# A change to a kernel

A Trainium2 kernel in Tile for eight cores. Each change is traced through the code before it is run; then its result is given, and at the end why.

## The inputs

From the reference program:

~~~python
D_MODEL = 1024
BATCH = 1
SEQ = 512
DEPTH = 2
CHUNK = 64
N_MIXERS = 2
N_CONV_LAYERS = (DEPTH + 1) // 2
N_SSD_LAYERS = DEPTH // 2
N_MOD = 6
EPS = 1e-6
SC_WIDTH = 3
M_EXPAND = 2
M_D_INNER = M_EXPAND * D_MODEL
M_HEAD_DIM = 64
M_N_HEADS = M_D_INNER // M_HEAD_DIM
M_N_GROUPS = 8
M_HEADS_PER_GROUP = M_N_HEADS // M_N_GROUPS
M_D_STATE = 128
M_CONV_WIDTH = 4
M_CONV_DIM = M_D_INNER + 2 * M_N_GROUPS * M_D_STATE
M_IN_DIM = M_D_INNER + M_CONV_DIM + M_N_HEADS
SSD_CHUNK = CHUNK
D_FF = -(-8 * D_MODEL // (3 * 256)) * 256
kernel_name = "hybrid_shortconv_ssd_streaming_trunk"
_drawn_inputs = setup_float32
def setup_float32(seed: int = 0) -> dict:
    key = jax.random.key(0)
    ks = jax.random.split(key, 20)
    f32 = jnp.float32
    nrm = lambda k, shape, scale: jax.random.normal(k, shape, f32) * scale
    dt_init = jnp.exp(jax.random.uniform(ks[11], (N_SSD_LAYERS, M_N_HEADS), f32,
                                         np.log(1e-3), np.log(1e-1)))
    return {
        "x": nrm(ks[0], (BATCH, SEQ, D_MODEL), 1.0),
        "c": nrm(ks[1], (BATCH, D_MODEL), 1.0),
        "ada_w": nrm(ks[2], (D_MODEL, DEPTH * N_MOD * D_MODEL), 0.5 * D_MODEL ** -0.5),
        "ada_b": nrm(ks[3], (DEPTH * N_MOD * D_MODEL,), 0.02),
        "norm_g": 1.0 + nrm(ks[4], (DEPTH, 4, D_MODEL), 0.02),
        "a_w_in": nrm(ks[5], (N_CONV_LAYERS, D_MODEL, 3 * D_MODEL), D_MODEL ** -0.5),
        "a_conv_w": nrm(ks[6], (N_CONV_LAYERS, SC_WIDTH, D_MODEL), SC_WIDTH ** -0.5),
        "a_w_out": nrm(ks[7], (N_CONV_LAYERS, D_MODEL, D_MODEL), D_MODEL ** -0.5),
        "m_w_in": nrm(ks[8], (N_SSD_LAYERS, D_MODEL, M_IN_DIM), D_MODEL ** -0.5),
        "m_conv_w": nrm(ks[9], (N_SSD_LAYERS, M_CONV_WIDTH, M_CONV_DIM), M_CONV_WIDTH ** -0.5),
        "m_conv_b": nrm(ks[10], (N_SSD_LAYERS, M_CONV_DIM), 0.02),
        "m_dt_bias": dt_init + jnp.log(-jnp.expm1(-dt_init)),
        "m_a_log": jnp.log(jax.random.uniform(ks[12], (N_SSD_LAYERS, M_N_HEADS), f32, 1.0, 16.0)),
        "m_d": 1.0 + nrm(ks[13], (N_SSD_LAYERS, M_N_HEADS), 0.1),
        "m_norm_g": 1.0 + nrm(ks[14], (N_SSD_LAYERS, M_D_INNER), 0.02),
        "m_w_out": nrm(ks[15], (N_SSD_LAYERS, M_D_INNER, D_MODEL), M_D_INNER ** -0.5),
        "f_w_in": nrm(ks[16], (DEPTH, D_MODEL, 2 * D_FF), D_MODEL ** -0.5),
        "f_w_out": nrm(ks[17], (DEPTH, D_FF, D_MODEL), D_FF ** -0.5),
    }
def setup_float32(seed=0):
    import zlib
    import numpy as np
    out = dict(_drawn_inputs(seed))
    spreads = {}
    factors = {'norm_g': 2.715, 'm_conv_b': 8.0, 'm_d': 28.264, 'm_norm_g': 42.831}
    for name, (base, spread) in spreads.items():
        noise = np.random.default_rng([zlib.crc32(name.encode()), seed]).standard_normal(out[name].shape)
        drawn = base * np.exp(spread * noise) if base else spread * noise
        out[name] = __import__('jax').numpy.asarray(drawn.astype(out[name].dtype))
    for name, factor in factors.items():
        out[name] = (out[name] * factor).astype(out[name].dtype)
    return out
def setup_inputs():
    return {k: jnp.asarray(v).astype(jnp.bfloat16) for k, v in setup_float32(0).items()}
~~~

## The kernel

This version passes the check below. Parts that the changes do not touch are left out, as marked.

~~~python
from concourse import mybir, bass
F32 = mybir.dt.float32
BF = mybir.dt.bfloat16
I32 = mybir.dt.int32
ALU = mybir.AluOpType
ACTF = mybir.ActivationFunctionType
AX = mybir.AxisListType
G8 = [list(range(8))]
ET = mybir.EngineType
CORES = ("core_a", "core_b", "hbm")
P = 128
T = 512
NPC = 2
PT = T // NPC
ST = PT // 8
CH = 128
NCH = PT // CH
FF = 352
EPS = 1e-6
def input_shard_spec():
    return {
        "c": (None, CORES),
        "ada_w": (CORES, None),
        "a_conv_w": (None, None, CORES),
        "a_w_out": (None, CORES, None),
        "m_dt_bias": (None, CORES),
        "m_a_log": (None, CORES),
        "m_d": (None, CORES),
        "m_norm_g": (None, CORES),
        "m_w_out": (None, CORES, None),
        "f_w_out": (None, CORES, None),
    }
class Op:
    def __init__(self, eng, dur, fn, lat, banks, ready, idx):
        self.eng, self.dur, self.fn, self.lat, self.banks, self.ready, self.idx = eng, dur, fn, lat, banks, ready, idx
        self.preds, self.succs, self.tail, self.uses = {}, [], 0.0, []
class Bank:
    def __init__(self):
        self.left, self.end, self.id = 0, 0.0, None
class Plan:
    def __init__(self):
        self.ops, self.writer, self.readers = [], {}, {}
    def op(self, eng, dur, rd, wr, fn, lat=0.0, banks=(), ready=0.0):
        o = Op(eng, dur, fn, lat, banks, ready, len(self.ops))
        self.ops.append(o)
        def dep(p, raw):
            if p is o:
                return
            d = 0.16 if p.eng != eng else (0.13 if raw and eng != "PE" else 0.0)
            if raw:
                d += p.lat
            o.preds[p] = max(o.preds.get(p, 0.0), d)
        for k in rd:
            if k in self.writer:
                dep(self.writer[k], True)
        for k in wr:
            if k in self.writer:
                dep(self.writer[k], True)
            for r in self.readers.get(k, ()):
                dep(r, False)
        for k in rd:
            self.readers.setdefault(k, []).append(o)
        for k in wr:
            self.writer[k] = o
            self.readers[k] = []
        for k in set(list(rd) + list(wr)):
            if isinstance(k, Bank):
                o.uses.append(k)
                k.left += 1
        return o
    def run(self, start, nbanks, busy, window=0.25):
        for o in self.ops:
            for p in o.preds:
                p.succs.append(o)
        for o in reversed(self.ops):
            o.tail = o.dur + max([s.preds[o] + s.tail for s in o.succs], default=0.0)
        wait = {o: len(o.preds) for o in self.ops}
        ready = {o: max(o.ready, start) for o in self.ops}
        cand = [o for o in self.ops if not wait[o]]
        free = {"PE": start, "ACT": start, "DVE": start, "POOL": start, "SP": start}
        pool = [(busy.get(i, start), i) for i in range(nbanks)]
        placed = 0
        while cand:
            best = None
            starts = []
            for o in cand:
                s = max(ready[o], free[o.eng])
                if o.banks:
                    if len(pool) < len(o.banks):
                        continue
                    pool.sort()
                    s = max(s, pool[len(o.banks) - 1][0])
                starts.append((s, o))
            assert starts, "no PSUM bank"
            s0, o0 = min(starts, key=lambda x: (x[0], -x[1].tail))
            s, o = max(((s, o) for s, o in starts if o.eng == o0.eng and s <= s0 + window), key=lambda x: (x[1].tail, -x[0]))
            cand.remove(o)
            for b in o.banks:
                b.id = pool.pop(0)[1]
            end = s + o.dur
            free[o.eng] = end
            o.fn()
            placed += 1
            for b in o.uses:
                b.left -= 1
                b.end = max(b.end, end)
                if not b.left:
                    pool.append((b.end + 0.16, b.id))
            for n in o.succs:
                ready[n] = max(ready[n], end + n.preds[o])
                wait[n] -= 1
                if not wait[n]:
                    cand.append(n)
        assert placed == len(self.ops), "cycle"
def kernel(tc, ins, outs):
    from contextlib import ExitStack
    nc = tc.nc
    out = outs[0]
    V, A, PE, PL, SP = nc.vector, nc.scalar, nc.tensor, nc.gpsimd, nc.sync
    with ExitStack() as es:
        es.enter_context(nc.allow_low_precision("bf16 matmul operands"))
        es.enter_context(nc.allow_non_contiguous_dma("small vectors"))
        const = es.enter_context(tc.tile_pool(name="const", bufs=1))
        wp = es.enter_context(tc.tile_pool(name="w", bufs=1))
        big = es.enter_context(tc.tile_pool(name="big", bufs=1))
        wk = es.enter_context(tc.tile_pool(name="wk", bufs=1))
        psum = es.enter_context(tc.tile_pool(name="psum", bufs=1, space=bass.MemoryType.PSUM))
        pbank = [psum.tile([P, 512], F32, name=f"bank{i}") for i in range(8)]
        def bank(i, dt=F32):
            return pbank[i][:] if dt == F32 else pbank[i][:].bitcast(dt)
        cvec = const.tile([P, 1], BF, name="cvec")
        v1 = const.tile([96, P], BF, name="v1")
        v2 = const.tile([96, P], BF, name="v2")
        with tc.manual_schedule(engines={ET.Activation}):
            A.dma_start(out=cvec[:], in_=ins["c"][0, :].rearrange("(p o) -> p o", o=1))
            A.preload_act_table_set("natural_log_exp_and_others")
            A.dma_start(out=v1[:], in_=ins["ada_b"][:].rearrange("(j q) -> j q", q=P))
            A.dma_start(out=v2[0:64, :], in_=ins["norm_g"][:, :, :].rearrange("i n (f q) -> (i n f) q", q=P))
            A.dma_start(out=v2[64:67, :], in_=ins["a_conv_w"][0, :, :])
        pid = SP.partition_id()
        queue = []
        depth = [4]
        mixing = [False]
        def load(out, in_):
            i = SP.dma_start(out=out, in_=in_)
            if len(queue) >= depth[0]:
                tc.add_manual_dep(i.ins, queue[-depth[0]].ins.name,
                                  mybir.DependencyInfo(mybir.DependencyClass.Sync, mybir.DependencyReason.DATA),
                                  reason="short load queue")
            queue.append(i)
            if mixing[0]:
                issue_small()
        smalls = []
        def small(out, in_):
            smalls.append((out, in_))
        def issue_small():
            if smalls:
                o, i = smalls.pop(0)
                SP.dma_start(out=o, in_=i)
# ... lines 160 to 166 left out
        cb0 = const.tile([1, 4, P], BF, name="cb0")
        small(cb0[0:1, 0:2, :],
                     ins["m_conv_b"][0:1, bass.ds(pid * 256, 256)].rearrange("o (j q) -> o j q", q=P))
        for k in range(2):
            small(cb0[0:1, 2 + k, :], ins["m_conv_b"][0:1, bass.ds(pid * P + 2048 + 1024 * k, P)])
        dtb = const.tile([P, 4], BF, name="dtb")
        small(dtb[:], ins["m_dt_bias"][0:1, :].to_broadcast([P, 4]))
        alog = const.tile([P, 4], BF, name="alog")
        small(alog[:], ins["m_a_log"][0:1, :].to_broadcast([P, 4]))
        dsk = const.tile([P, 2], BF, name="dsk")
        dv = ins["m_d"][0, :].rearrange("(b h) -> h b", h=2)
        for h in range(2):
            small(dsk[64 * h:64 * h + 64, :], dv[h:h + 1, :].to_broadcast([64, 2]))
        ada = wp.tile([P, 96, P], BF, name="ada", tag="sh1")
        adav = ins["ada_w"][:, :].rearrange("p (j q) -> p j q", q=P)
        def load_ada(lo, hi):
            for j in range(lo, hi, 8):
                load(ada[:, j:j + 8, :], adav[:, j:j + 8, :])
        xboth = wp.tile([P, 8, 1024], BF, name="xboth", tag="sh0")
        xin = xboth[:, 0:4, :]
        xn = xboth[:, 4:8, :]
        xv = ins["x"][0, :, :].rearrange("(k p) d -> p k d", p=P)
        load(xin[:, 0, :], xv[:, 0, :])
        load_ada(0, 8)
        load(xin[:, 1, :], xv[:, 1, :])
        load_ada(8, 16)
        load(xin[:, 2, :], xv[:, 2, :])
        load(xin[:, 3, :], xv[:, 3, :])
        wa = wp.tile([P, 8, 3, P], BF, name="wa")
        for b in (1, 2, 0):
            for kh in range(2):
                load(wa[:, 4 * kh:4 * kh + 4, b, :],
                             ins["a_w_in"][0, 512 * kh:512 * kh + 512, bass.ds(pid * P + b * 1024, P)].rearrange("(k p) q -> p k q", p=P))
        load_ada(16, 48)
        wao = wp.tile([P, 8, P], BF, name="wao")
        load(wao[:], ins["a_w_out"][0, :, :].rearrange("p (f q) -> p f q", q=P))
        xo = const.tile([ST * NPC, 1024], BF, name="xo")
        for q in range(NPC):
            load(xo[q * ST:(q + 1) * ST, :], ins["x"][0, bass.ds(pid * ST + q * PT, ST), :])
        wfi, wfo = [], []
        def load_ffn(i):
            w = wp.tile([P, 8, 2, FF], BF, name=f"wfi{i}")
            for kh in range(2):
                for b in range(2):
                    load(w[:, 4 * kh:4 * kh + 4, b, :],
                                 ins["f_w_in"][i, 512 * kh:512 * kh + 512, bass.ds(pid * FF + b * 2816, FF)].rearrange("(k p) q -> p k q", p=P))
            wo = wp.tile([P, 3, 1024], BF, name=f"wfo{i}")
            for k in range(2):
                load(wo[:, k, :], ins["f_w_out"][i, k * P:(k + 1) * P, :])
            load(wo[0:96, 2, :], ins["f_w_out"][i, 256:352, :])
            wfi.append(w)
            wfo.append(wo)
        load_ffn(0)
        mixing[0] = True
        depth[0] = 2
        load_ada(48, 96)
        wm = wp.tile([P, 8, 772], BF, name="wm")
        def wmcol(lo, n, off):
            for kh in range(2):
                load(wm[:, 4 * kh:4 * kh + 4, lo:lo + n],
                             ins["m_w_in"][0, 512 * kh:512 * kh + 512, bass.ds(off, n)].rearrange("(k p) q -> p k q", p=P))
        wmcol(512, 128, pid * 128 + 4096)
        wmcol(640, 128, pid * 128 + 5120)
        wmcol(768, 4, pid * 4 + 6144)
        wmcol(256, 256, pid * 256 + 2048)
        wmcol(0, 256, pid * 256)
        depth[0] = 1
        wmo = wp.tile([P, 2, 1024], BF, name="wmo")
        for k in range(2):
            load(wmo[:, k, :], ins["m_w_out"][0, k * P:(k + 1) * P, :])
        load_ffn(1)
        while smalls:
            issue_small()
        ident = const.tile([P, P], BF, name="ident")
        PL.memset(ident[:], 0.0)
        PL.affine_select(out=ident[:], in_=ident[:], compare_op=ALU.not_equal, fill=1.0, base=0,
                         pattern=[[-1, P]], channel_multiplier=1)
        ident8 = const.tile([P, P], BF, name="ident8")
        V.tensor_scalar(out=ident8[:], in0=ident[:], scalar1=0.125, scalar2=None, op0=ALU.mult)
        onesm = const.tile([P, P], BF, name="onesm")
        V.memset(onesm[:], 1.0 / 1024.0)
        onesf = const.tile([P, P], F32, name="onesf")
        V.memset(onesf[:], 1.0)
        onesr = const.tile([1, PT], BF, name="onesr")
        V.memset(onesr[:], 1.0)
        epsc = const.tile([P, 1], F32, name="epsc")
        V.memset(epsc[:], EPS)
        trif = const.tile([P, P], F32, name="trif")
        trib = const.tile([P, P], BF, name="trib")
        neg = const.tile([P, 4, P], BF, name="neg")
        def ssd_consts():
            PL.affine_select(out=trif[:], in_=onesf[:], compare_op=ALU.is_ge, fill=0.0, base=0,
                             pattern=[[1, P]], channel_multiplier=-1)
            PL.memset(neg[:], 0.0)
            for h in range(4):
                PL.affine_select(out=neg[:, h, :], in_=neg[:, h, :], compare_op=ALU.is_ge, fill=-1e30, base=0,
                                 pattern=[[1, P]], channel_multiplier=-1)
        def rsqrt(dst, ms, tmp):
            A.activation(out=tmp, in_=ms, func=ACTF.Ln, bias=epsc[:])
            A.activation(out=dst, in_=tmp, func=ACTF.Exp, scale=-0.5)
        def sigmoid(t, src):
            A.activation(out=t, in_=src, func=ACTF.Exp, scale=-1.0)
            A.activation(out=t, in_=t, func=ACTF.Ln, bias=1.0)
            A.activation(out=t, in_=t, func=ACTF.Exp, scale=-1.0)
        csg = const.tile([P, 1], F32, name="csg")
        with tc.high_priority():
            sigmoid(csg[:], cvec[:])
        sc = const.tile([P, 1], BF, name="sc")
        PL.tensor_tensor(out=sc[:], in0=csg[:], in1=cvec[:], op=ALU.mult)
        vt = const.tile([P, 192], F32, name="vt")
        modt = const.tile([P, 96], F32, name="modt")
        allps = {}
        def mod_dot(lo, hi, pm):
            PE.matmul(pm[:, 0:hi - lo], lhsT=v1[:], rhs=ident8[0:96, lo:hi], start=True, stop=False)
            for j in range(lo, hi):
                PE.matmul(pm[:, j - lo:j - lo + 1], lhsT=ada[:, j, :], rhs=sc[:], start=False, stop=j == hi - 1)
        def mod_share(lo, hi):
            n = hi - lo
            allps[lo] = const.tile([P, 8, n], F32, name=f"allp{lo}")
            with tc.collective(replica_groups=G8, shared_outs=[allps[lo][:]], sems=1, stream=f"m{lo}") as cc:
                inc = cc.remote_dma_broadcast_einops(allps[lo][:], parts[lo][:], remote_sem=cc.sems[0], repeat="R p f -> S p R f")
                cc.wait_inc(cc.sems[0], inc, acquire=[allps[lo][:]])
        parts = {lo: const.tile([P, hi - lo], F32, name=f"part{lo}") for lo, hi in ((0, 16), (16, 48), (48, 96))}
        def mod_fin(lo, hi):
            V.tensor_reduce(out=modt[:, lo:hi], in_=allps[lo][:].rearrange("p r j -> p j r"), axis=AX.X, op=ALU.add)
        def vec_transpose():
            pv = bank(1, BF)
            PE.transpose(pv[:, 0:67], v2[0:67, :], ident[0:67, 0:67])
            V.tensor_copy(vt[:, 96:163], pv[:, 0:67])
        Sv = const.tile([P, 4, 8], F32, name="Sv")
        Gv = const.tile([P, 4, 8], F32, name="Gv")
        def modj(L, k):
            return modt[:, (L * 3 + k) * 8:(L * 3 + k + 1) * 8]
        def ng(L, post):
            o = 96 + ((L // 2) * 4 + (L % 2) * 2 + post) * 8
            return vt[:, o:o + 8]
        def mod_pre(L):
            V.scalar_tensor_tensor(out=Sv[:, L, :], in0=modj(L, 1), scalar=1.0, in1=ng(L, 0), op0=ALU.add, op1=ALU.mult)
        def mod_post(L):
            V.tensor_tensor(out=Gv[:, L, :], in0=modj(L, 2), in1=ng(L, 1), op=ALU.mult)
        hfull = [big.tile([P, 8, 8, ST], BF, name=f"h{q}") for q in range(NPC)]
        xr = [big.tile([P, 8, ST], F32, name=f"xr{q}") for q in range(NPC)]
        dga = const.tile([P, 3, P], BF, name="dga")
        ssq = const.tile([P, 4], F32, name="ssq")
        rst = const.tile([P, 4], F32, name="rst")
        rlt = const.tile([P, 4], F32, name="rlt")
        def xhat(k):
            V.tensor_scalar(out=xn[:, k, :], in0=xin[:, k, :], scalar1=rst[:, k:k + 1], scalar2=None, op0=ALU.mult)
# ... lines 315 to 322 left out
        def first_h(q, f):
            o = hin[q][f // 4][:, f % 4, :]
            s = pts[q, f // 4][:, (f % 4) * 256:(f % 4 + 1) * 256]
            if f // 4:
                A.activation(out=o, in_=s, func=ACTF.Identity, scale=Sv[:, 0, f:f + 1], bias=modt[:, f:f + 1])
            else:
                V.tensor_scalar(out=o, in0=s, scalar1=Sv[:, 0, f:f + 1], scalar2=modt[:, f:f + 1],
                                op0=ALU.mult, op1=ALU.add)
        def sqa(k):
            A.activation(out=xn[:, k, :], in_=xin[:, k, :], func=ACTF.Square, scale=1.0 / 32.0, accum_out=ssq[:, k:k + 1])
        pts = {}
        hin = [[wk.tile([P, 4, PT], BF, name=f"hi{q}{fh}") for fh in range(2)] for q in range(NPC)]
        with tc.manual_schedule(engines={ET.Activation, ET.DVE, ET.PE}):
# ... lines 336 to 352 left out
            rsqrt(rst[:, 2:4], ssq[:, 2:4], rlt[:, 2:4])
        plan = Plan()
        op = plan.op
        COL = 0.00053
        def pv_(b, dt=F32):
            return bank(b.id, dt)
        ys = [wk.tile([P, 8, 8, ST], BF, name=f"ys{q}") for q in range(NPC)]
        ya = [wk.tile([P, 8, 8, ST], BF, name=f"ya{q}") for q in range(NPC)]
        held = []
        def y_partial(q, blocks):
            nb = len(blocks)
            bs = [Bank() for _ in range(4)]
            held.append(bs)
            passes = [list(range(nb))] if nb < 3 else [list(range(nb - 1)), [nb - 1]]
            def mm(fp, ps):
                for i in range(2):
                    for n in ps:
                        w, rhs, _ = blocks[n]
                        PE.matmul(pv_(bs[fp])[:, i * PT:(i + 1) * PT], lhsT=w(fp * 2 + i), rhs=rhs,
                                  start=n == 0 and i == 0, stop=n == nb - 1 and i == 1)
            def evac(fp):
                o = ys[q][:, :, 2 * fp:2 * fp + 2, :].rearrange("p r f t -> p f r t")
                i_ = pv_(bs[fp]).rearrange("p (f r t) -> p f r t", f=2, t=ST)
                if fp % 2:
                    V.tensor_copy(o, i_)
                else:
                    A.copy(o, i_)
            for ps in passes:
                for fp in range(4):
                    new = () if ps[0] else (bs if nb == 3 and fp == 0 else () if nb == 3 else (bs[fp],))
                    hold = [("hold", id(bs))]
                    op("PE", COL * PT * 2 * len(ps), [k for n in ps for k in blocks[n][2]] + ([] if len(new) == 4 else hold),
                       [bs[fp]] + (hold if len(new) == 4 else []),
                       lambda fp=fp, ps=ps: mm(fp, ps), banks=new)
                    if ps[-1] == nb - 1:
                        op("DVE" if fp % 2 else "ACT", 0.6 if fp % 2 else 0.48, [bs[fp]], [f"ys{q}.{fp}"], lambda fp=fp: evac(fp))
            def send():
                with tc.collective(replica_groups=G8, shared_outs=[ya[q][:]], sems=1, stream=f"q{q}") as cc:
# ... lines 391 to 395 left out
        def bcf(ap):
            return ap.unsqueeze(2).to_broadcast([P, 8, ST])
        def bct(ap):
            return ap.unsqueeze(1).to_broadcast([P, 8, ST])
        csq = [wk.tile([P, 8, ST], BF, name=f"csq{q}") for q in range(NPC)]
        cgy = [wk.tile([P, 8, ST], F32, name=f"cgy{q}") for q in range(NPC)]
        ct1 = [wk.tile([P, 8, ST], F32, name=f"ct1{q}") for q in range(NPC)]
        crl = [wk.tile([P, ST], F32, name=f"crl{q}") for q in range(NPC)]
        crs = [wk.tile([P, ST], F32, name=f"crs{q}") for q in range(NPC)]
        hs = [wk.tile([P, 8, ST], BF, name=f"hs{q}") for q in range(NPC)]
        osd = [wk.tile([ST, 1024], BF, name=f"os{q}") for q in range(NPC)]
        def op_rsqrt(ms, col, n, q, dst, tmp, kd, kt):
            op("ACT", 0.18, [ms], [kt], lambda: A.activation(out=tmp, in_=col(), func=ACTF.Ln, bias=epsc[:]))
            op("ACT", 0.12, [kt], [kd], lambda: A.activation(out=dst, in_=tmp, func=ACTF.Exp, scale=-0.5))
        def chain(L, q):
            py, ms, ms2 = Bank(), Bank(), Bank()
            def isum():
                for s in range(8):
                    PE.matmul(pv_(py)[:, 0:PT], lhsT=ident[:], rhs=ya[q][:, s, :, :].rearrange("p f t -> p (f t)"),
                              start=s == 0, stop=s == 7)
            def mean(b):
                for f in range(8):
                    PE.matmul(pv_(b)[:, 0:ST], lhsT=onesm[:], rhs=csq[q][:, f, :], start=f == 0, stop=f == 7)
            def pyv():
                return pv_(py)[:, 0:PT].rearrange("p (f t) -> p f t", t=ST)
            mk = "mod1" if L < 2 else "mod2"
            mk2 = "mod1" if L < 1 else "mod2"
            op("PE", COL * PT * 8, [f"ya{q}"], [py], isum, banks=(py,))
            op("ACT", 0.27, [py], [f"csq{q}"], lambda: A.activation(out=csq[q][:], in_=pyv(), func=ACTF.Square))
            op("DVE", 0.34, [py, mk], [f"cgy{q}"], lambda: V.tensor_tensor(out=cgy[q][:], in0=pyv(), in1=bcf(Gv[:, L, :]), op=ALU.mult))
            op("PE", 0.2, [f"csq{q}"], [ms], lambda: mean(ms), banks=(ms,))
            op_rsqrt(ms, lambda: pv_(ms)[:, 0:ST], ST, q, crs[q][:], crl[q][:], f"crs{q}", f"crl{q}")
            op("DVE", 0.34, [f"cgy{q}", f"crs{q}"], [f"ct1{q}"],
               lambda: V.tensor_tensor(out=ct1[q][:], in0=cgy[q][:], in1=bct(crs[q][:]), op=ALU.mult))
            if L == 3:
                fin = Bank()
                op("DVE", 0.34, [f"ct1{q}", f"xr{q}"], [f"hs{q}"],
                   lambda: V.tensor_tensor(out=hs[q][:], in0=ct1[q][:], in1=xr[q][:], op=ALU.add))
                def turn():
                    for f in range(8):
                        PE.transpose(pv_(fin, BF)[0:ST, f * P:(f + 1) * P], hs[q][:, f, :], ident[:])
                def send():
                    orc = wp.tile([ST, 8, 1024], BF, name=f"orc{q}", tag=f"sh{q}")
                    with tc.collective(replica_groups=G8, shared_outs=[orc[:]], sems=1, stream=f"q{q}") as cc:
                        inc = cc.remote_dma_broadcast_einops(orc[:], osd[q][:], remote_sem=cc.sems[0], repeat="R p e -> S p R e")
                        cc.wait_inc(cc.sems[0], inc, acquire=[orc[:]])
                    SP.dma_start(out=out[0, q * PT:(q + 1) * PT, :].rearrange("(r t) d -> t r d", t=ST), in_=orc[:])
                op("PE", 0.6, [f"hs{q}"], [fin], turn, banks=(fin,))
                op("ACT", 0.5, [fin], [f"os{q}a"], lambda: A.copy(osd[q][:, 0:512], pv_(fin, BF)[0:ST, 0:512]))
                op("DVE", 0.6, [fin], [f"os{q}b"], lambda: V.tensor_copy(osd[q][:, 512:1024], pv_(fin, BF)[0:ST, 512:1024]))
                op("POOL", 0.1, [f"os{q}a", f"os{q}b"], [], send, lat=6.0)
                return
            op("DVE", 0.34, [f"ct1{q}", f"xr{q}"], [f"xr{q}"],
               lambda: V.tensor_tensor(out=xr[q][:], in0=ct1[q][:], in1=xr[q][:], op=ALU.add))
            op("ACT", 0.31, [f"xr{q}"], [f"csq{q}"], lambda: A.activation(out=csq[q][:], in_=xr[q][:], func=ACTF.Square))
            op("DVE", 0.34, [f"xr{q}", mk2], [f"cgy{q}"],
               lambda: V.tensor_tensor(out=cgy[q][:], in0=xr[q][:], in1=bcf(Sv[:, L + 1, :]), op=ALU.mult))
            op("PE", 0.2, [f"csq{q}"], [ms2], lambda: mean(ms2), banks=(ms2,))
            op_rsqrt(ms2, lambda: pv_(ms2)[:, 0:ST], ST, q, crs[q][:], crl[q][:], f"crs{q}", f"crl{q}")
            op("DVE", 0.34, [f"cgy{q}", f"crs{q}"], [f"ct1{q}"],
               lambda: V.tensor_tensor(out=ct1[q][:], in0=cgy[q][:], in1=bct(crs[q][:]), op=ALU.mult))
            op("DVE", 0.34, [f"ct1{q}", mk2], [f"hs{q}"],
               lambda: V.tensor_tensor(out=hs[q][:], in0=ct1[q][:], in1=bcf(modj(L + 1, 0)), op=ALU.add))
            def send():
                with tc.collective(replica_groups=G8, shared_outs=[hfull[q][:]], sems=1, stream=f"q{q}") as cc:
                    inc = cc.remote_dma_broadcast_einops(
                        hfull[q][:].rearrange("p r f t -> p r (f t)"), hs[q][:].rearrange("p f t -> p (f t)"),
                        remote_sem=cc.sems[0], repeat="R p e -> S p R e")
                    cc.wait_inc(cc.sems[0], inc, acquire=[hfull[q][:]])
            op("POOL", 0.1, [f"hs{q}"], [f"h{q}"], send, lat=2.3)
        def proj(dst, q, w):
            for k in range(8):
                PE.matmul(dst, lhsT=w(k), rhs=hfull[q][:, :, k, :], start=k == 0, stop=k == 7)
        def op_proj(q, w, n=P, ready=0.0):
            b = Bank()
            op("PE", COL * PT * 8, [f"h{q}"], [b], lambda: proj(pv_(b)[0:n, 0:PT], q, w), banks=(b,), ready=ready)
            return b
        def start(q):
            bs = [Bank(), Bank()]
            for k in (2 * q, 2 * q + 1):
                if q:
                    op("DVE", 0.4, [], [f"xn{k}"], lambda k=k: xhat(k))
            def flips(fh):
                pts[q, fh] = pt = pv_(bs[fh], BF)
                for i in range(4):
                    for kk in range(2):
                        PE.transpose(pt[:, i * 256 + kk * P:i * 256 + (kk + 1) * P],
                                     xn[:, 2 * q + kk, (4 * fh + i) * P:(4 * fh + i + 1) * P], ident[:])
            for fh in range(2):
                if q:
                    op("PE", 0.6, [f"xn{2 * q}", f"xn{2 * q + 1}"], [bs[fh]], lambda fh=fh: flips(fh), banks=(bs[fh],))
            for i in range(4):
                for fh in range(2):
                    f = 4 * fh + i
                    op("ACT" if fh else "DVE", 0.45 if fh else 0.32, [bs[fh]] if q else [], [f"hin{q}"] if f == 7 else [f"hin{q}.{f}"],
                       lambda f=f: first_h(q, f))
        def extras():
            b, b2, b3, b4 = Bank(), Bank(), Bank(), Bank()
            op("PE", 0.9, [], [b], lambda: mod_dot(16, 48, pv_(b)), banks=(b,), ready=15.0)
            op("DVE", 0.1, [b], ["part16"], lambda: V.tensor_copy(parts[16][:], pv_(b)[:, 0:32]))
            op("POOL", 0.1, ["part16"], ["allp16"], lambda: mod_share(16, 48), lat=2.5)
            op("DVE", 0.75, ["allp16"], ["mod1"], lambda: (mod_fin(16, 48), mod_post(0), mod_pre(1), mod_post(1)))
            def rows():
                for f in range(8):
                    PE.transpose(pv_(b2, BF)[:, f * 64:(f + 1) * 64], xo[:, f * P:(f + 1) * P], ident[0:64, 0:64])
            op("PE", 0.5, [], [b2], rows, banks=(b2,), ready=17.0)
            for q in range(NPC):
                op("DVE", 0.33, [b2], [f"xr{q}"], lambda q=q: V.tensor_copy(
                    xr[q][:], pv_(b2, BF)[:, 0:512].rearrange("p (f t) -> p f t", t=64)[:, :, q * ST:(q + 1) * ST]))
        def extras2():
            b, b2 = Bank(), Bank()
            op("PE", 1.35, [], [b], lambda: mod_dot(48, 96, pv_(b)), banks=(b,), ready=38.0)
            op("DVE", 0.1, [b], ["part48"], lambda: V.tensor_copy(parts[48][:], pv_(b)[:, 0:48]))
            op("POOL", 0.1, ["part48"], ["allp48"], lambda: mod_share(48, 96), lat=3.0)
            op("DVE", 1.0, ["allp48"], ["mod2"],
               lambda: (mod_fin(48, 96), mod_pre(2), mod_post(2), mod_pre(3), mod_post(3)))
            op("POOL", 1.5, [], ["trif"], ssd_consts, ready=35.0)
            op("DVE", 0.15, ["trif"], ["trib"], lambda: V.tensor_copy(trib[:], trif[:]))
            op("PE", 0.1, [], [b2], lambda: PE.transpose(pv_(b2, BF)[:, 0:85], v2[0:85, :], ident[0:85, 0:85]), banks=(b2,), ready=38.0)
            op("DVE", 0.1, [b2], ["vm"], lambda: V.tensor_copy(vm[:], pv_(b2, BF)[:, 67:85]))
            for i in range(16):
                op("DVE", 0.165, ["vm"], [f"dgm{i // 4}"] if i % 4 == 3 else [f"dgm{i // 4}.{i}"],
                   lambda b=i // 4, k=i % 4: V.tensor_scalar(out=dgm[:, b, k, :], in0=ident[:], scalar1=vm[:, 4 * b + k:4 * b + k + 1],
                                                             scalar2=None, op0=ALU.mult))
            op("DVE", 0.1, ["vm"], ["dskf"], lambda: V.tensor_copy(dskf[:], dsk[:]))
            for i in range(2):
                op("DVE", 0.165, ["dskf"], [f"dgd{i}"],
                   lambda b=i: V.tensor_scalar(out=dgd[:, b, :], in0=ident[:], scalar1=dskf[:, b:b + 1], scalar2=None, op0=ALU.mult))
            op("ACT", 0.1, ["vm"], ["na0"], lambda: A.activation(out=na[:], in_=alog[:], func=ACTF.Exp))
            op("DVE", 0.1, ["na0"], ["na"], lambda: V.tensor_scalar(out=na[:], in0=na[:], scalar1=-1.0, scalar2=None, op0=ALU.mult))
            op("DVE", 0.05, [], ["pre0"], lambda: V.memset(pre[:, :, 0:3], 0.0))
        cv = big.tile([P, 2 + T], BF, name="cv")
        V.memset(cv[:, 0:2], 0.0)
        csb = [wk.tile([P, PT], BF, name=f"csb{q}") for q in range(NPC)]
        bsb = [wk.tile([P, PT], BF, name=f"bsb{q}") for q in range(NPC)]
        bu = [wk.tile([P, PT], BF, name=f"bu{q}") for q in range(NPC)]
        def conv_mixer(q):
            def proj0(b, s):
                for n, k in enumerate((0, 4, 1, 5, 2, 6, 3, 7)):
                    PE.matmul(pv_(b)[:, 0:PT], lhsT=wa[:, k, s, :], rhs=hin[q][k // 4][:, k % 4, :], start=n == 0, stop=n == 7)
            hk = [f"hin{q}"] + [f"hin{q}.{f}" for f in range(7)]
            bc, bv, bb, b4 = Bank(), Bank(), Bank(), Bank()
            op("PE", 1.3, hk, [bc], lambda: proj0(bc, 1), banks=(bc,))
            op("ACT", 0.27, [bc], [f"csb{q}"], lambda: A.copy(csb[q][:], pv_(bc)[:, 0:PT]))
            op("PE", 1.3, hk, [bv], lambda: proj0(bv, 2), banks=(bv,))
            op("DVE", 0.34, [bv, f"csb{q}"], [f"cv{q}"],
               lambda: V.tensor_tensor(out=cv[:, 2 + q * PT:2 + (q + 1) * PT], in0=pv_(bv)[:, 0:PT], in1=csb[q][:], op=ALU.mult))
            op("PE", 1.3, hk, [bb], lambda: proj0(bb, 0), banks=(bb,))
            op("ACT", 0.27, [bb], [f"bsb{q}"], lambda: A.copy(bsb[q][:], pv_(bb)[:, 0:PT]))
            def taps():
                for k in range(3):
                    PE.matmul(pv_(b4)[:, 0:PT], lhsT=dga[:, k, :], rhs=cv[:, q * PT + k:q * PT + k + PT], start=k == 0, stop=k == 2)
            op("PE", 0.45, [f"cv{i}" for i in range(q + 1)], [b4], taps, banks=(b4,))
            op("DVE", 0.34, [b4, f"bsb{q}"], [f"bu{q}"],
               lambda: V.tensor_tensor(out=bu[q][:], in0=pv_(b4)[:, 0:PT], in1=bsb[q][:], op=ALU.mult))
            y_partial(q, [(lambda f: wao[:, f, :], bu[q][:], [f"bu{q}"])])
        gu = [wk.tile([P, 3, PT], BF, name=f"gu{q}") for q in range(NPC)]
        fth = [wk.tile([P, PT], F32, name=f"fth{m}") for m in range(3)]
        def ffn(i, q):
            for m in range(3):
                n = 128 if m < 2 else 96
                rdy = (24.0 if m == 0 else 0.0) if i == 0 else 0.0
                bg = op_proj(q, lambda k, m=m, n=n: wfi[i][:, k, 0, m * P:m * P + n], n, rdy)
                th = fth[m][0:n, :]
                op("ACT", 0.27, [bg], [f"fth{m}"], lambda bg=bg, th=th, n=n: A.activation(out=th, in_=pv_(bg)[0:n, 0:PT], func=ACTF.Exp, scale=-1.0))
                op("ACT", 0.31, [], [f"fth{m}"], lambda th=th: A.activation(out=th, in_=th, func=ACTF.Ln, bias=1.0))
                op("ACT", 0.31, [], [f"fth{m}"], lambda th=th: A.activation(out=th, in_=th, func=ACTF.Exp, scale=-1.0))
                bu_ = op_proj(q, lambda k, m=m, n=n: wfi[i][:, k, 1, m * P:m * P + n], n)
                op("DVE", 0.34, [bg], [f"fth{m}"],
                   lambda bg=bg, th=th, n=n: V.tensor_tensor(out=th, in0=th, in1=pv_(bg)[0:n, 0:PT], op=ALU.mult))
                op("DVE", 0.34, [bu_, f"fth{m}"], [f"gu{q}.{m}"],
                   lambda b=bu_, th=th, n=n, m=m: V.tensor_tensor(out=gu[q][0:n, m, :], in0=th, in1=pv_(b)[0:n, 0:PT], op=ALU.mult))
            blocks = []
            for m in range(3):
                n = 128 if m < 2 else 96
                blocks.append((lambda f, m=m, n=n: wfo[i][0:n, m, f * P:(f + 1) * P], gu[q][0:n, m, :], [f"gu{q}.{m}"]))
            y_partial(q, blocks)
        vm = const.tile([P, 18], F32, name="vm")
        dgm = const.tile([P, 4, 4, P], BF, name="dgm")
        dgd = const.tile([P, 2, P], BF, name="dgd")
        na = const.tile([P, 4], F32, name="na")
        dskf = const.tile([P, 2], F32, name="dskf")
        pre = big.tile([P, 4, 4 + T], BF, name="pre")
        xbc = big.tile([P, 4, T], BF, name="xbc")
        state = big.tile([P, 4, 64], F32, name="state")
        stateb = big.tile([P, 4, 64], BF, name="stateb")
        sth = [wk.tile([P, 2 * PT], F32, name=f"sth{i}") for i in range(2)]
        def op_sig(b, t, key):
            op("ACT", 0.48, [b], [key], lambda: A.activation(out=t, in_=pv_(b), func=ACTF.Exp, scale=-1.0))
            op("ACT", 0.52, [], [key], lambda: A.activation(out=t, in_=t, func=ACTF.Ln, bias=1.0))
            op("ACT", 0.52, [], [key], lambda: A.activation(out=t, in_=t, func=ACTF.Exp, scale=-1.0))
        sM = [wk.tile([P, 4, P], BF, name=f"sM{c}") for c in range(NCH)]
        sxw = [wk.tile([P, 4, 64], BF, name=f"sxw{c}") for c in range(NCH)]
        sy1 = [wk.tile([P, 256], F32, name=f"sy1{c}") for c in range(NCH)]
        sy2 = [wk.tile([P, 256], BF, name=f"sy2{c}") for c in range(NCH)]
        def ssd(q):
            t0 = q * PT
            n = 4 * NCH
            def wt(name, shape, dt=F32):
                return wk.tile(shape, dt, name=f"{name}{q}")
# ... lines 596 to 601 left out
            for b in (2, 3, 0, 1):
                bk = op_proj(q, lambda k, b=b: wm[:, k, 256 + b * P:256 + (b + 1) * P])
                op("DVE" if b % 2 else "ACT", 0.33 if b % 2 else 0.27, [bk, "pre0"], [f"pre{b}.{q}"],
                   lambda b=b, bk=bk: (V.tensor_copy if b % 2 else A.copy)(pre[:, b, 3 + t0:3 + t0 + PT], pv_(bk)[:, 0:PT]))
            bd, bc = Bank(), Bank()
            def dts():
                for c in range(NCH):
                    for k in range(8):
                        PE.matmul(pv_(bd)[:, 4 * c:4 * c + 4], lhsT=hc[:, k, c * CH:(c + 1) * CH], rhs=wm[:, k, 768:772], start=k == 0, stop=k == 7)
            dx, ab, dt, ldt = wt("sdx", [P, NCH, 4]), wt("sab", [P, NCH, 4]), wt("sdt", [P, NCH, 4]), wt("sldt", [P, n])
            da, dah, dal = wt("sda", [P, NCH, 4]), wt("sdah", [P, NCH, 4], BF), wt("sdal", [P, NCH, 4], BF)
            ecd, bE, dte, wst = wt("secd", [P, 2, NCH, 4]), wt("sbE", [P, n]), wt("sdte", [P, n]), wt("swst", [P, NCH, 4])
            K = lambda s: f"{s}{q}"
            op("PE", 0.5, yk, [bd], dts, banks=(bd,))
            op("DVE", 0.08, [bd], [K("dx")], lambda: V.tensor_tensor(
                out=dx[:], in0=pv_(bd)[:, 0:n].rearrange("p (c h) -> p c h", h=4), in1=dtb[:].unsqueeze(1).to_broadcast([P, NCH, 4]), op=ALU.add))
            op("DVE", 0.08, [K("dx")], [K("ab")], lambda: V.scalar_tensor_tensor(
                out=ab[:], in0=dx[:], scalar=-1.0, in1=dx[:], op0=ALU.mult, op1=ALU.max))
            op("ACT", 0.1, [], [K("ab")], lambda: A.activation(out=ab[:], in_=ab[:], func=ACTF.Exp, scale=-1.0))
            op("ACT", 0.1, [], [K("ab")], lambda: A.activation(out=ab[:], in_=ab[:], func=ACTF.Ln, bias=1.0))
            op("DVE", 0.08, [K("ab"), K("dx")], [K("dt")], lambda: V.scalar_tensor_tensor(
                out=dt[:], in0=dx[:], scalar=1e-30, in1=ab[:], op0=ALU.max, op1=ALU.add))
            op("ACT", 0.1, [K("dt")], [K("ldt")], lambda: A.activation(out=ldt[:], in_=dt[:].rearrange("p c h -> p (c h)"), func=ACTF.Ln))
            op("DVE", 0.08, [K("dt"), "na"], [K("da")], lambda: V.tensor_tensor(
                out=da[:], in0=dt[:], in1=na[:].unsqueeze(1).to_broadcast([P, NCH, 4]), op=ALU.mult))
            op("DVE", 0.08, [K("da")], [K("dah")], lambda: V.tensor_copy(dah[:], da[:]))
            op("DVE", 0.08, [K("da"), K("dah")], [K("dal")], lambda: V.tensor_tensor(out=dal[:], in0=da[:], in1=dah[:], op=ALU.subtract))
            def cums():
                PE.matmul(pv_(bc)[:, 0:n], lhsT=trif[:], rhs=da[:].rearrange("p c h -> p (c h)"), start=True, stop=True)
                PE.matmul(pv_(bc)[:, n:2 * n], lhsT=onesf[:], rhs=da[:].rearrange("p c h -> p (c h)"), start=True, stop=True)
            op("PE", 0.4, [K("da"), "trif"], [bc], cums, banks=(bc,))
            op("DVE", 0.08, [bc, K("ldt")], [K("bE")], lambda: V.tensor_tensor(out=bE[:], in0=ldt[:], in1=pv_(bc)[:, 0:n], op=ALU.subtract))
            op("DVE", 0.08, [bc, K("bE")], [K("dte")], lambda: V.tensor_tensor(out=dte[:], in0=pv_(bc)[:, n:2 * n], in1=bE[:], op=ALU.add))
            op("ACT", 0.08, [bc], [K("ecd")], lambda: A.activation(
                out=ecd[:].rearrange("p a c h -> p (a c h)"), in_=pv_(bc)[:, 0:2 * n], func=ACTF.Exp))
            op("ACT", 0.1, [K("dte")], [K("wst")], lambda: A.activation(out=wst[:].rearrange("p c h -> p (c h)"), in_=dte[:], func=ACTF.Exp))
            E = wt("sE", [P, NCH, 4, P], BF)
            for c in range(NCH):
                bp = Bank()
                def decays(c=c, bp=bp):
                    pcs = pv_(bp)
                    for h in range(4):
                        o = pcs[:, h * P:(h + 1) * P]
                        PE.matmul(o, lhsT=dah[:, c, h:h + 1].to_broadcast([P, P]), rhs=trib[:], start=h == 0, stop=False)
                        PE.matmul(o, lhsT=dal[:, c, h:h + 1].to_broadcast([P, P]), rhs=trib[:], start=False, stop=h == 3)
                    PE.matmul(pcs, lhsT=ident[:], rhs=neg[:].rearrange("p h l -> p (h l)"), start=False, stop=True,
                              skip_group_check=True)
                op("PE", 0.85, [K("dah"), K("dal"), "trib", "trif"], [bp], decays, banks=(bp,))
                for h in range(4):
                    op("ACT", 0.25, [bp, K("bE")], [f"E{q}{c}{h}"], lambda c=c, h=h, bp=bp: A.activation(
                        out=E[:, c, h, :], in_=pv_(bp)[:, h * P:(h + 1) * P], func=ACTF.Exp, bias=bE[:, 4 * c + h:4 * c + h + 1]))
            for b2 in (1, 0):
                bk = Bank()
                for i in range(2):
                    b = 2 * b2 + i
                    def taps(b=b, i=i, bk=bk):
                        for k in range(4):
                            PE.matmul(pv_(bk)[:, i * PT:(i + 1) * PT], lhsT=dgm[:, b, k, :], rhs=pre[:, b, t0 + k:t0 + k + PT],
                                      start=k == 0, stop=False)
                        PE.matmul(pv_(bk)[:, i * PT:(i + 1) * PT], lhsT=cb0[:, b, :], rhs=onesr[:], start=False, stop=True)
                    op("PE", COL * PT * 5, [f"pre{b}.{x}" for x in range(q + 1)] + [f"dgm{b}"], [bk], taps, banks=() if i else (bk,))
                op_sig(bk, sth[b2][:], f"sth{b2}")
                op("DVE", 0.6, [bk, f"sth{b2}"], [f"xbc{b2}.{q}"], lambda b2=b2, bk=bk: V.tensor_tensor(
                    out=xbc[:, 2 * b2:2 * b2 + 2, t0:t0 + PT], in0=sth[b2][:].rearrange("p (b t) -> p b t", b=2),
                    in1=pv_(bk).rearrange("p (b t) -> p b t", b=2), op=ALU.mult))
            bz = Bank()
            for c in range(NCH):
                def zs(c=c):
                    for k in range(8):
                        PE.matmul(pv_(bz)[:, c * PT:(c + 1) * PT], lhsT=hc[:, k, c * CH:(c + 1) * CH], rhs=wm[:, k, 0:256],
                                  start=k == 0, stop=k == 7)
                op("PE", COL * PT * 8, yk, [bz], zs, banks=() if c else (bz,))
            op_sig(bz, sth[1][:], "sth1")
            sz = wt("ssz", [P, NCH, PT], BF)
            op("DVE", 0.6, [bz, "sth1"], [K("sz")], lambda: V.tensor_tensor(
                out=sz[:].rearrange("p c e -> p (c e)"), in0=sth[1][:], in1=pv_(bz), op=ALU.mult))
            ss, rl, rg = wt("sss", [P, NCH]), wt("srl", [P, NCH]), wt("srg", [P, NCH])
            yz, yt, yn = wt("syz", [P, NCH, 256], BF), wt("syt", [P, NCH, 256], BF), wt("syn", [P, 2, PT], BF)
            bn = Bank()
            for c in range(NCH):
                tc0 = t0 + c * CH
                first = q == 0 and c == 0
                last = q == NPC - 1 and c == NCH - 1
                Kc = lambda s, c=c: f"{s}{q}{c}"
                cbs, xb_ = wt(f"scb{c}", [P, P], BF), wt(f"sxb{c}", [P, 3 * P], BF)
                M, xw, y1, y2 = sM[c], sxw[c], sy1[c], sy2[c]
                b1, b2_, by = Bank(), Bank(), Bank()
                op("PE", 0.08, [f"xbc1.{q}"], [b1], lambda b1=b1, tc0=tc0: PE.matmul(
                    pv_(b1)[:, 0:P], lhsT=xbc[:, 2, tc0:tc0 + CH], rhs=xbc[:, 3, tc0:tc0 + CH], start=True, stop=True), banks=(b1,))
                op("ACT", 0.16, [b1], [Kc("cbs")], lambda b1=b1, cbs=cbs: A.copy(cbs[:], pv_(b1)[:, 0:P]))
                def flip3(b2_=b2_, tc0=tc0):
                    for b in (2, 0, 1):
                        PE.transpose(pv_(b2_, BF)[:, b * P:(b + 1) * P], xbc[:, b, tc0:tc0 + CH], ident[:])
                op("PE", 0.22, [f"xbc1.{q}", f"xbc0.{q}"], [b2_], flip3, banks=(b2_,))
                op("ACT", 0.37, [b2_], [Kc("sxb")], lambda b2_=b2_, xb_=xb_: A.copy(xb_[:], pv_(b2_, BF)[:, 0:384]))
                op("DVE", 0.34, [f"E{q}{c}{h}" for h in range(4)] + [Kc("cbs")], [f"M.{c}"], lambda c=c, M=M, cbs=cbs: V.tensor_tensor(
                    out=M[:], in0=E[:, c], in1=cbs[:].unsqueeze(1).to_broadcast([P, 4, P]), op=ALU.mult))
                if not last:
                    op("DVE", 0.34, [b2_, K("wst")], [f"xw.{c}"], lambda c=c, b2_=b2_, xw=xw: V.tensor_tensor(
                        out=xw[:], in0=pv_(b2_, BF)[:, 0:256].rearrange("p (h e) -> p h e", h=4),
                        in1=wst[:, c, :].unsqueeze(2).to_broadcast([P, 4, 64]), op=ALU.mult))
                def ymm(c=c, by=by, M=M, xb_=xb_, first=first, tc0=tc0):
                    Y = pv_(by)
                    for b in range(2):
                        PE.matmul(Y[:, b * P:(b + 1) * P], lhsT=xbc[:, b, tc0:tc0 + CH], rhs=dgd[:, b, :], start=b == 0, stop=b == 1)
                    for h in range(4):
                        PE.matmul(Y[:, h * 64:(h + 1) * 64], lhsT=M[:, h, :], rhs=xb_[:, h * 64:(h + 1) * 64], start=False,
                                  stop=True, skip_group_check=True)
                    if not first:
                        PE.matmul(Y[:, 256:512], lhsT=xbc[:, 3, tc0:tc0 + CH], rhs=stateb[:].rearrange("p h e -> p (h e)"),
                                  start=False, stop=True, skip_group_check=True)
                op("PE", 0.45, [f"M.{c}", Kc("sxb"), f"xbc0.{q}", f"xbc1.{q}", "dgd0", "dgd1"] + ([] if first else ["stateb"]), [by], ymm, banks=(by,))
                if not last:
                    bs = Bank()
                    op("PE", 0.15, [Kc("sxb"), f"xw.{c}"], [bs], lambda bs=bs, xb_=xb_, xw=xw: PE.matmul(
                        pv_(bs)[:, 0:256], lhsT=xb_[:, 256:384], rhs=xw[:].rearrange("p h e -> p (h e)"), start=True, stop=True), banks=(bs,))
                    if first:
                        op("DVE", 0.33, [bs], ["state"], lambda bs=bs: V.tensor_copy(
                            state[:], pv_(bs)[:, 0:256].rearrange("p (h e) -> p h e", h=4)))
                    else:
                        op("DVE", 0.34, [K("ecd")], ["state"], lambda c=c: V.tensor_tensor(
                            out=state[:], in0=state[:], in1=ecd[:, 1, c, :].unsqueeze(2).to_broadcast([P, 4, 64]), op=ALU.mult))
                        op("DVE", 0.34, [bs], ["state"], lambda bs=bs: V.tensor_tensor(
                            out=state[:], in0=state[:], in1=pv_(bs)[:, 0:256].rearrange("p (h e) -> p h e", h=4), op=ALU.add))
                    op("POOL", 0.35, ["state"], ["stateb"], lambda: PL.tensor_copy(stateb[:], state[:]))
                if first:
                    op("DVE", 0.34, [by, K("sz")], [Kc("yz")], lambda c=c, by=by: V.tensor_tensor(
                        out=yz[:, c, :], in0=pv_(by)[:, 0:256], in1=sz[:, c, :], op=ALU.mult))
                else:
                    op("DVE", 0.34, [by, K("ecd")], [f"y1.{c}"], lambda c=c, by=by, y1=y1: V.tensor_tensor(
                        out=y1[:].rearrange("p (h e) -> p h e", h=4), in0=pv_(by)[:, 256:512].rearrange("p (h e) -> p h e", h=4),
                        in1=ecd[:, 0, c, :].unsqueeze(2).to_broadcast([P, 4, 64]), op=ALU.mult))
                    op("DVE", 0.34, [by, f"y1.{c}"], [f"y2.{c}"], lambda by=by, y1=y1, y2=y2: V.tensor_tensor(
                        out=y2[:], in0=y1[:], in1=pv_(by)[:, 0:256], op=ALU.add))
                    op("DVE", 0.2, [f"y2.{c}", K("sz")], [Kc("yz")], lambda c=c, y2=y2: V.tensor_tensor(
                        out=yz[:, c, :], in0=y2[:], in1=sz[:, c, :], op=ALU.mult))
                op("ACT", 0.4, [Kc("yz")], [Kc("yt"), Kc("ss")], lambda c=c: A.activation(
                    out=yt[:, c, :], in_=yz[:, c, :], func=ACTF.Square, scale=1.0 / 16.0, accum_out=ss[:, c:c + 1]))
                op("ACT", 0.19, [Kc("ss")], [Kc("rl")], lambda c=c: A.activation(out=rl[:, c:c + 1], in_=ss[:, c:c + 1], func=ACTF.Ln, bias=epsc[:]))
                op("ACT", 0.1, [Kc("rl")], [Kc("rg")], lambda c=c: A.activation(out=rg[:, c:c + 1], in_=rl[:, c:c + 1], func=ACTF.Exp, scale=-0.5))
                op("DVE", 0.2, [Kc("yz"), Kc("rg")], [Kc("yt")], lambda c=c: V.tensor_scalar(
                    out=yt[:, c, :], in0=yz[:, c, :], scalar1=rg[:, c:c + 1], scalar2=None, op0=ALU.mult))
                def back(c=c):
                    for b in range(2):
                        PE.transpose(pv_(bn, BF)[:, b * PT + c * CH:b * PT + (c + 1) * CH], yt[:, c, b * P:(b + 1) * P], ident[:])
                op("PE", 0.15, [Kc("yt")], [bn], back, banks=() if c else (bn,))
            op("ACT", 0.36, [bn], [K("yn0")], lambda: A.activation(out=yn[:, 0, :], in_=pv_(bn, BF)[:, 0:PT], func=ACTF.Copy, scale=vm[:, 16:17]))
            op("DVE", 0.26, [bn], [K("yn1")], lambda: V.tensor_scalar(
                out=yn[:, 1, :], in0=pv_(bn, BF)[:, PT:2 * PT], scalar1=vm[:, 17:18], scalar2=None, op0=ALU.mult))
            y_partial(q, [(lambda f, b=b: wmo[:, b, f * P:(f + 1) * P], yn[:, b, :], [K(f"yn{b}")]) for b in range(2)])
        DEPTH4 = 4
        start(0)
        start(1)
        for L in range(DEPTH4):
            for q in range(NPC):
                if L == 0:
                    conv_mixer(q)
                    if q == 0:
                        extras()
                elif L == 2:
                    ssd(q)
                else:
                    ffn(L // 2, q)
            for q in range(NPC):
                chain(L, q)
                if L == 0 and q == 0:
                    extras2()
        with tc.manual_schedule(engines={ET.PE, ET.Pool, ET.DVE, ET.Activation}):
            plan.run(9.0, 8, {2: 12.0, 3: 12.0, 0: 9.0, 1: 9.0})
~~~

## The check

Each version is built for the chip and then run in the instruction-level simulator with its race detector on. The run must end, and the outputs must be finite and agree with the reference within bounds. A version can fail by a data race, a semaphore race, a deadlock, NaN or inf, wrong values, a read of memory that it has not written, or a refusal by the build. The simulator fills memory that was never written with NaN and refuses most reads of bytes that still belong to an earlier tile. Tile gives a tile its slot at its first write; tiles of one tag take their slots in the order in which the code first writes them, while other ready work may be reordered; a deadlock over slots is found when the kernel is built.

## Change 1, to the kernel above

~~~diff
--- before.py
+++ after.py
@@ -17,6 +17,9 @@
 NCH = PT // CH
 FF = 352
 EPS = 1e-6
+LEAD = [[3.0, 0.0]] * 4
+LEADC = 2.0
+LEADX = 10.0
 def input_shard_spec():
     return {
         "c": (None, CORES),
@@ -39,10 +42,11 @@
         self.left, self.end, self.id = 0, 0.0, None
 class Plan:
     def __init__(self):
-        self.ops, self.writer, self.readers = [], {}, {}
+        self.ops, self.writer, self.readers, self.lead = [], {}, {}, 0.0
     def op(self, eng, dur, rd, wr, fn, lat=0.0, banks=(), ready=0.0):
         o = Op(eng, dur, fn, lat, banks, ready, len(self.ops))
         self.ops.append(o)
+        o.lead = self.lead
         def dep(p, raw):
             if p is o:
                 return
@@ -92,12 +96,13 @@
                     s = max(s, pool[len(o.banks) - 1][0])
                 starts.append((s, o))
             assert starts, "no PSUM bank"
-            s0, o0 = min(starts, key=lambda x: (x[0], -x[1].tail))
-            s, o = max(((s, o) for s, o in starts if o.eng == o0.eng and s <= s0 + window), key=lambda x: (x[1].tail, -x[0]))
+            s0, o0 = min(starts, key=lambda x: (x[0], -x[1].tail - x[1].lead))
+            s, o = max(((s, o) for s, o in starts if o.eng == o0.eng and s <= s0 + window), key=lambda x: (x[1].tail + x[1].lead, -x[0]))
             cand.remove(o)
             for b in o.banks:
                 b.id = pool.pop(0)[1]
             end = s + o.dur
+            o.at = s
             free[o.eng] = end
             o.fn()
             placed += 1
@@ -216,6 +221,7 @@
             load(wo[0:96, 2, :], ins["f_w_out"][i, 256:352, :])
             wfi.append(w)
             wfo.append(wo)
+        depth[0] = 2
         load_ffn(0)
         mixing[0] = True
         depth[0] = 2
@@ -659,7 +665,7 @@
                             PE.matmul(pv_(bk)[:, i * PT:(i + 1) * PT], lhsT=dgm[:, b, k, :], rhs=pre[:, b, t0 + k:t0 + k + PT],
                                       start=k == 0, stop=False)
                         PE.matmul(pv_(bk)[:, i * PT:(i + 1) * PT], lhsT=cb0[:, b, :], rhs=onesr[:], start=False, stop=True)
-                    op("PE", COL * PT * 5, [f"pre{b}.{x}" for x in range(q + 1)] + [f"dgm{b}"], [bk], taps, banks=() if i else (bk,))
+                    op("PE", COL * PT * 5, [f"pre{b}.{x}" for x in range(q + 1)] + [f"dgm{b}"] + [f"dgm{b}.{4 * b + x}" for x in range(3)], [bk], taps, banks=() if i else (bk,))
                 op_sig(bk, sth[b2][:], f"sth{b2}")
                 op("DVE", 0.6, [bk, f"sth{b2}"], [f"xbc{b2}.{q}"], lambda b2=b2, bk=bk: V.tensor_tensor(
                     out=xbc[:, 2 * b2:2 * b2 + 2, t0:t0 + PT], in0=sth[b2][:].rearrange("p (b t) -> p b t", b=2),
@@ -754,17 +760,21 @@
         start(1)
         for L in range(DEPTH4):
             for q in range(NPC):
+                plan.lead = LEAD[L][q]
                 if L == 0:
                     conv_mixer(q)
                     if q == 0:
+                        plan.lead = LEADX
                         extras()
                 elif L == 2:
                     ssd(q)
                 else:
                     ffn(L // 2, q)
             for q in range(NPC):
+                plan.lead = LEAD[L][q] + LEADC
                 chain(L, q)
                 if L == 0 and q == 0:
+                    plan.lead = 0.0
                     extras2()
         with tc.manual_schedule(engines={ET.PE, ET.Pool, ET.DVE, ET.Activation}):
             plan.run(9.0, 8, {2: 12.0, 3: 12.0, 0: 9.0, 1: 9.0})
~~~

### Trace

**Step 1. The hunks.**
1. `LEAD`, `LEADC`, `LEADX`: Python floats only.
2. `Plan.__init__` and `op`: `self.lead`, copied to `o.lead`.
3. `run`: both selection keys add `lead`; `o.at = s` is stored.
4. `depth[0] = 2` before `load_ffn(0)`: touches the manual dependencies of the loads into `wfi0`, `wfo0`.
5. SSD conv `taps`: three more read keys per block for `dgm`.
6. Main loop: sets `plan.lead` around `conv_mixer`, `extras`, `ssd`, `ffn`, `chain`, `extras2`.

No tile, semaphore, shape or operand is added. The emission order of planned operations changes, and with it the PSUM bank numbers.

**Step 2. Names and indices.** `LEAD = [[3.0, 0.0]] * 4` gives four rows of two; L runs 0..3 and q runs 0..1, so `LEAD[3][1]` is the last index and exists. The aliased rows are never written. `start(0)` and `start(1)` run before the first assignment and use the initial 0.0. Every `Op` is made by `Plan.op`, so `o.lead` exists before `run` reads it. `o.at` has no reader in the printed lines. Closed.

**Step 3. Load depth.** Inside `load`, `len(queue) >= depth[0]` makes load n depend on `queue[-2]`, which is load n-2, before `queue.append(i)`. The first FFN load is tied to the load of the second-last row set, a middle one to two loads before it, and the last likewise. Before the change the tie was to n-4. Every edge points backwards on one queue, so no cycle arises. `mixing[0]` is still False, so the `smalls` order is unchanged. Fewer loads in flight only delays `wfi0`. Closed.

**Step 4. The new keys.** The writers are `[f"dgm{i // 4}"] if i % 4 == 3 else [f"dgm{i // 4}.{i}"]`. For b=0 these are `dgm0.0`, `dgm0.1`, `dgm0.2`, `dgm0`; for b=3, `dgm3.12`, `dgm3.13`, `dgm3.14`, `dgm3`. The new reads `dgm{b}.{4 * b + x}`, x in 0..2, give 0..2 and 12..14. They match. `extras2()` is called at L=0, ahead of `ssd` at L=2, so the writers are registered. Previously three of the four taps could legally be emitted after their matmul; now all four must precede it. This hunk removes a hazard that reordering could expose.

**Step 5. Can another missing key bite under the new order?** The planner calls `o.fn()` in the chosen order, and Tile orders accesses by that emission. A read emitted before its write would be wrong, so each reader needs its writer's key, or a chain of keys back to it.
- `hin`: f=7 writes `hin{q}`, the others `hin{q}.{f}`; `hk` lists all eight.
- `cv`: taps read `cv0..cvq`. `pre` likewise, and each `pre` copy reads `pre0`.
- `neg` is written under `trif`; `decays` reads `trif` and `trib`.
- `vm` in the `yn` scales has no key, but `yn` follows `xbc`, which follows `dgm`, which follows `vm`.
- `dgd`: `ymm` names both keys. `na`: `da` names it.
- `Gv[0]`, `Sv[1]`, `Gv[1]`, and `modj(1, 0)` = columns 24:32, lie in `mod1`; `modj(2, 0)` = 48:56 lies in `mod2`, which chain L=1 names through `mk2`.
- `xr{q}` comes from `extras` and is named by the chain.

Buffers reused across q or L (`sth1`, `fth`, `gu`, `sM`, `sxw`, `sy1`, `state`, `stateb`, `csq`) carry the same key at each use, and `dep` also ties a new writer to old readers. `hc` and `yk` are left out. No hole appears.

**Step 6. Untracked banks at the start.** `first_h` for q=0 reads `pts[0, fh]` with read list `[]`, so the plan does not know those banks. The filling lines are left out; `{2: 12.0, 3: 12.0}` appears to be the guard. Could an operation take bank 2 before all eight reads are emitted? At 9.0 DVE holds four `first_h` (1.28) and two `xhat` (0.8), ending near 11.1; a small `pre0` memset may add 0.05. ACT holds four at 0.45, ending at 10.8. All these have lead 0.0. Operations with lead 3.0 in `conv_mixer(0)` need every `hin0` key, so cannot overtake. `extras` with lead 10 begins at 15.0 and 17.0. The q=1 flips take earlier banks since the pool sorts by time. The start-time minimum therefore still emits those reads before 12.0. Closed by `ready=15.0` and `hk`.

**Step 7. PSUM exhaustion.** Could `assert starts` fire? The large taker is the FFN `y_partial`, four banks at `fp == 0`, held until pass two, which needs `gu{q}.2` and so two more banks for the m=2 projections. A stall would come if both q held four while an m=2 projection is unplaced. The m=2 projections read only `h{q}`, available before `gu{q}.0` and `gu{q}.1`, and their tail runs through exp, ln, exp, two multiplies and the last pass. Both have the same lead within one q, so their relative priority is unchanged. Across q, the 3.0 pushes q=0 to finish and release first. In `ssd`, `bn` is held over two chunks and `bz` until `sz`; the rest free on ACT or DVE operations. A stall is not shown, though the exact schedule cannot be walked by hand.

**Step 8. Bank reuse.** A bank returns only when `b.left` is 0, after the last user is emitted, so a new owner's writes follow old reads and Tile supplies the wait. Two matmul groups sharing `bk` or `bz` both write the Bank key, so the second `start` follows the finished first group. The Trainium skill's PSUM page says a first-matmul flag clears bits and not data, so the finished half survives.

**Step 9. Collectives across cores.** Pool order may change between streams q0, q1, m16, m48. Every core builds the same deterministic order, and every wait follows its own send, so no cross wait appears. Overwriting `ya[q]` remotely needs h from all cores, sent after `isum` on each; overwriting `hfull[q]` needs every core's partials, made after its projections. These are data chains, untouched by priority. `orc1` reuses the slot of `ada`; `mod_dot(48, 96)` is an ancestor of `mod2` and so comes first.

**Step 10. Weighing.** No fault was followed to a failure. The riskiest access is the `dgm` read in `taps` under new order, closed by the added `dgm{b}.{4 * b + x}` keys. The remaining doubts are planner bank exhaustion and the left-out keys. The forecast is that the version passes.

Verdict before the run: it passes the check (chance of passing: 88 in 100).

### Result

The version passed the check.

## Why change 1 passed

A near version read memory that it had not written, or went out of bounds:

~~~text
concourse.bass_interp.WorkerFailure: Worker process crashed during simulation: 1 (exit code 1), 2 (exit code 1), 3 (exit code 1), 4 (exit code 1), 5 (exit code 1), 7 (exit code 1), 8 (exit code 1)
Worker 1 raised RuntimeError: Attempt to read data for sbuf tensor dgm_343 (id: 86) accessed memory that's uninitialized
(The other workers' errors are in this exception's `raised`, and on stderr.)
~~~

From that version to this one:

~~~diff
--- before.py
+++ after.py
@@ -666,5 +666,5 @@
                                       start=k == 0, stop=False)
                         PE.matmul(pv_(bk)[:, i * PT:(i + 1) * PT], lhsT=cb0[:, b, :], rhs=onesr[:], start=False, stop=True)
-                    op("PE", COL * PT * 5, [f"pre{b}.{x}" for x in range(q + 1)] + [f"dgm{b}"], [bk], taps, banks=() if i else (bk,))
+                    op("PE", COL * PT * 5, [f"pre{b}.{x}" for x in range(q + 1)] + [f"dgm{b}"] + [f"dgm{b}.{4 * b + x}" for x in range(3)], [bk], taps, banks=() if i else (bk,))
                 op_sig(bk, sth[b2][:], f"sth{b2}")
                 op("DVE", 0.6, [bk, f"sth{b2}"], [f"xbc{b2}.{q}"], lambda b2=b2, bk=bk: V.tensor_tensor(
~~~

The easiest place to break is `taps`, whose four matmuls read `dgm[:, b, k, :]` for k = 0..3. `extras2` writes each block with four DVE operations: k = 3 under `dgm{b}`, the others under `dgm{b}.{i}`. The rule comes from the code: `Plan.run` emits an operation once its `preds` are placed, and `preds` come only from keys. A write that no key names may be emitted after its reader, so the reader meets unwritten bytes.

With only `dgm{b}` read, the other three writes have no successor, so their tail is just their 0.165. The choice by `x[1].tail + x[1].lead` can put them behind other DVE work. The near version did so: "dgm_343 ... uninitialized". The message names no reader; `taps` is the only printed one, and the two versions differ only in its key list.

The added `dgm{b}.{4 * b + x}` for x in 0..2 gives 0, 1, 2 for b = 0 and 12, 13, 14 for b = 3, exactly the writers' names. All four writes now precede the read on any schedule, and the three gain its tail.

The starting kernel had the same missing keys. There only the emission order that its priorities happened to give protected the reads; no line did.

On a chip. No chip run of this version is shown, and a pass in the simulator leaves that open.

The trace in hindsight. Step 4 decided it: it matched the new names to the writers' and saw that three of four `dgm` writes could earlier be emitted after their matmul. The near version confirms that hazard. 

Step 6 rested on left-out lines, since the banks that `pts[0, fh]` uses are not printed and `{2: 12.0, 3: 12.0}` was only taken as the guard. Step 5 set `hc` and `yk` aside as left out. Step 7 could not walk the whole schedule; the pass settles that `assert starts, "no PSUM bank"` did not fire for this order, and that the left-out keys held in this run. Other lead values are not run.

To carry over. When a change alters the priorities of a planner that orders operations by named keys, check that every reader names each key under which part of its tile is written, or follows it through a chain of keys. A block written under several names with only the last one read, and no chain of keys from the others to the reader, is ordered by luck.
